# A change to a kernel

A Trainium2 kernel in Tile. Each change is traced through the code before it is run; then its result is given, and at the end why.

## The inputs

From the reference program:

~~~python
D_MODEL = 1024
BATCH = 1
SEQ = 256
DEPTH = 2
MEM_LEN = 256
RNN_WIDTH = D_MODEL
RNN_BLOCKS = 4
RNN_BLOCK = RNN_WIDTH // RNN_BLOCKS
CONV_WIDTH = 4
LRU_C = 8.0
HEAD_DIM = 64
N_Q_HEADS = D_MODEL // HEAD_DIM
N_KV_HEADS = 2
GROUP = N_Q_HEADS // N_KV_HEADS
ATTN_WIDTH = N_Q_HEADS * HEAD_DIM
KV_WIDTH = N_KV_HEADS * HEAD_DIM
WINDOW = 128
BLOCK = 128
ROPE_THETA = 500000.0
ROT_DIM = HEAD_DIM // 4
IN_COLS = 2 * RNN_WIDTH + ATTN_WIDTH + 2 * KV_WIDTH + 2 * D_MODEL
CROSS_HEADS = 4
CROSS_HEAD_DIM = D_MODEL // CROSS_HEADS
CROSS_WIDTH = CROSS_HEADS * CROSS_HEAD_DIM
D_FF = -(-8 * D_MODEL // (3 * 256)) * 256
LN_EPS = 1e-5
DEEPNORM_ALPHA = (2 * DEPTH) ** 0.25
DEEPNORM_BETA = (8 * DEPTH) ** -0.25
NEG_INF = -1e30
D_ATTN = 512
ATTN_HEADS = 4
ATTN_QK_DIM = 64
ATTN_V_DIM = 128
Q_BLOCK = 128
REL_BUCKETS = 32
REL_MAX_DISTANCE = 128
SUBLN_EPS = 1e-5
D_HYENA = 512
HYENA_ORDER = 2
HYENA_SHORT_CONV = 3
N_DIRS = 2
FILTER_BANDS = 16
FILTER_WIDTH = 64
def setup_inputs(seed=0):
    out = dict(first_inputs(seed))
    for name, value in second_inputs(seed + 1).items():
        if name != "x":
            out[name + "_2"] = value
    return out
def setup_inputs(seed=0):
    import zlib
    import numpy as np
    out = dict(_drawn_inputs(seed))
    spreads = {}
    factors = {'conv_b': 2.744,
     'b_rg': 64.0,
     'b_ig': 57.977,
     'sinks': 8.0,
     'conv_b_2': 8.0,
     'flt_b1_2': 6.696,
     'flt_b2_2': 6.033,
     'flt_b3_2': 4.144,
     'flt_freq_2': 8.0}
    for name, (base, spread) in spreads.items():
        noise = np.random.default_rng([zlib.crc32(name.encode()), seed]).standard_normal(out[name].shape)
        drawn = base * np.exp(spread * noise) if base else spread * noise
        out[name] = __import__('jax').numpy.asarray(drawn.astype(out[name].dtype))
    for name, factor in factors.items():
        out[name] = (out[name] * factor).astype(out[name].dtype)
    return out
~~~

## The kernel

This version passes the check below. Parts that the changes do not touch are left out, as marked.

~~~python
import math
from types import SimpleNamespace
from contextlib import ExitStack
import numpy as np
import concourse.bass as bass
import concourse.tile as tile
from concourse import mybir
from concourse.masks import make_identity
from concourse._compat import with_exitstack
F32 = mybir.dt.float32
F32R = mybir.dt.float32r
AF = mybir.ActivationFunctionType
ALU = mybir.AluOpType
AX = mybir.AxisListType.X
PSUM = bass.MemoryType.PSUM
P = 128
D = 1024
KD = D // P
S = 256
TB = S // P
DEPTH = 2
D_FF = 2816
ALPHA = (2 * DEPTH) ** 0.25
LN_EPS = 1e-5
NEG = -1e30
MAGIC = 12582912.0
TWO_PI_A = 6.28125
TWO_PI_B = float(np.float32(0.0019350051879882812))
TWO_PI_C = 2.0 * math.pi - TWO_PI_A - TWO_PI_B
PI_LIM = 3.1415925
MAN = dict(engines={mybir.EngineType.PE, mybir.EngineType.SP})
NW = 3
NSLOT = 33
NTMP = 6
NKEEP = 5
L_LN = 2700.0
L_TX = 0.0
# ... lines 38 to 72 left out
class Chunk:
    def __init__(self, srcs, a, b, by_col, fns, hold=False):
        self.srcs, self.a, self.b, self.by_col, self.fns, self.hold = srcs, a, b, by_col, fns, hold
        self.raw = None
class Co:
    def __init__(self, gen, ready):
        self.gen, self.ready, self.done, self.done_t = gen, ready, False, 0.0
class Net:
    def __init__(self, ctx, tc, a):
        self.tc, self.nc, self.a = tc, tc.nc, a
        self.const = ctx.enter_context(tc.tile_pool(name="const", bufs=1))
        self.wraw = ctx.enter_context(tc.tile_pool(name="wraw", bufs=2))
        self.wspl = ctx.enter_context(tc.tile_pool(name="wspl", bufs=NW))
        self.slots = ctx.enter_context(tc.tile_pool(name="slots", bufs=NSLOT))
        self.sm = ctx.enter_context(tc.tile_pool(name="sm", bufs=2))
        self.ps = ctx.enter_context(tc.tile_pool(name="ps", bufs=4, space=PSUM))
        self.pa = ctx.enter_context(tc.tile_pool(name="pa", bufs=4, space=PSUM))
        self.dr = ctx.enter_context(tc.tile_pool(name="dr", bufs=1, space=bass.MemoryType.DRAM))
        self.n = 0
        self.t = 0.0
        self.chains, self.bg = [], []
        nc = self.nc
        self.ident = self.const.tile([P, P], F32, name="ident")
        make_identity(nc, self.ident)
        self.mhalf = self.const.tile([P, 4], F32, name="mhalf")
        nc.vector.memset(self.mhalf, -0.5)
    def spawn(self, gen, bg=False):
        co = Co(gen, self.t)
        (self.bg if bg else self.chains).append(co)
        return co
    def advance(self, co, pool):
        try:
            lat = next(co.gen)
            co.ready = self.t + (lat or 0.0)
        except StopIteration as e:
            co.done, co.done_t = True, self.t + (e.value or 0.0)
            pool.remove(co)
    def pump(self):
        while True:
            due = [c for c in self.chains if c.ready <= self.t]
            if not due:
                return
            self.advance(due[0], self.chains)
    def idle(self, until=None):
        for c in self.bg:
            if c.ready <= self.t:
                self.advance(c, self.bg)
                return
        nxt = [c.ready for c in self.chains + self.bg if c.ready > self.t]
        if until is not None:
            nxt.append(until)
        self.t = max(self.t, min(nxt))
    def wait(self, co):
        while not co.done:
            if any(c.ready <= self.t for c in self.chains):
                self.pump()
            elif co in self.bg and co.ready <= self.t:
                self.advance(co, self.bg)
            else:
                self.idle()
        while self.t < co.done_t:
            if any(c.ready <= self.t for c in self.chains):
                self.pump()
            else:
                self.idle(co.done_t)
    def run_stream(self, gen):
        items, halves = [], []
        state = {"end": False}
        def pull():
            while not state["end"]:
                try:
                    it = next(gen)
                except StopIteration:
                    state["end"] = True
                    return
                items.append(it)
                if isinstance(it, Chunk):
                    halves.extend([(it, 0), (it, 1)])
                    return
        dma_next, split_next = 0, 0
        chunks = []
        def dma_one():
            nonlocal dma_next
            while len(halves) // 2 <= dma_next and not state["end"]:
                pull()
            if dma_next >= len(halves) // 2:
                return
            c = halves[2 * dma_next][0]
            c.raw = self.wraw.tile([P, c.a, c.b], F32, tag="raw", name=self.nm("raw"))
            for sel, s in c.srcs:
                self.nc.sync.dma_start(c.raw if sel is None else c.raw[:, sel, :], s)
            dma_next += 1
        def split_one():
# ... lines 166 to 175 left out
            hi = self.wspl.tile([P] + shape, F32R, tag="wh", name=self.nm("wh"))
            lo = self.wspl.tile([P] + shape, F32R, tag="wl", name=self.nm("wl"))
# ... lines 178 to 207 left out
    def nm(self, s):
        self.n += 1
        return f"{s}_{self.n}"
    def slot(self, name, shape, dt=F32):
        return self.slots.tile([P] + list(shape), dt, tag="slot", name=self.nm(name))
    def hl(self, name, shape):
        return self.slot(name + "h", shape, F32R), self.slot(name + "l", shape, F32R)
    def fmt(self, name, n=2, dt=F32):
        return [self.slot(name, [4, S], dt) for _ in range(n)]
    def fmhl(self, name, n=2):
        return self.fmt(name + "h", n, F32R), self.fmt(name + "l", n, F32R)
    @staticmethod
    def pr(t, j):
        return t[j // 2][:, (j % 2) * 2:(j % 2) * 2 + 2, :]
    @staticmethod
    def ch(t, k):
        return t[k // 4][:, k % 4, :]
    def ch2(self, t, k, s=slice(None)):
        return self.ch(t[0], k)[:, s], self.ch(t[1], k)[:, s]
    def pr2(self, t, j):
        return self.pr(t[0], j), self.pr(t[1], j)
    def pst(self, shape, name="ps"):
        t = self.ps.tile([P, 512], F32, tag="ps", name=self.nm(name))
        return self.view(t, shape)
    def pch(self, shape, name="pc"):
        t = self.pa.tile([P, 512], F32, tag="pa", name=self.nm(name))
        return self.view(t, shape)
    def tmp(self, shape, name="s", dt=F32):
        t = self.sm.tile([P, 520], dt, tag="tmp", name=self.nm(name), bufs=NTMP)
        return self.view(t, shape)
    def keep(self, shape, name="s", dt=F32):
        t = self.sm.tile([P, 512], dt, tag="keep", name=self.nm(name), bufs=NKEEP)
        return self.view(t, shape)
    def tiny(self, n, name="t"):
        t = self.sm.tile([P, 16], F32, tag="tiny", name=self.nm(name), bufs=16)
        return t[:, :n]
    @staticmethod
    def view(t, shape):
        n = 1
        for s in shape:
            n *= s
        ap = t[:, :n]
        if len(shape) == 1:
            return ap
        if len(shape) == 2:
            return ap.rearrange("p (a b) -> p a b", a=shape[0])
        return ap.rearrange("p (a b c) -> p a b c", a=shape[0], b=shape[1])
    def split(self, hi, lo, src):
        self.nc.scalar.activation(hi, src, AF.Copy)
        self.nc.vector.tensor_tensor(lo, src, hi.bitcast(F32), op=ALU.subtract)
    def mm(self, out, l, r, start, stop):
        n = 1
        for d in out.shape[1:]:
            n *= d
        if l.dtype == F32R:
            self.t += n / 2.4 * (1 if n >= 256 else 4)
        else:
            self.t += n / 2.4 * (2 if l.shape[0] <= 64 else 4)
        self.nc.tensor.matmul(out, lhsT=l, rhs=r, start=start, stop=stop)
    def mm3(self, out, l, r, first, last):
        lh, ll = l
        rh, rl = r
        self.mm(out, lh, rh, first, False)
        self.mm(out, lh, rl, False, False)
        self.mm(out, ll, rh, False, last)
    def tr(self, out, in_):
        k = in_.shape[0]
        self.t += 107
        self.nc.tensor.transpose(out, in_, self.ident[:k, :k])
    def fm(self, w, c0, ncols, x, evac, kc=KD):
        step = 2048 // kc
        nm = step // 2 // P
        for c in range(c0, c0 + ncols, step):
            box = {}
            def half(h, wh, wl, c=c, box=box):
                xx = x()
                for i in range(h * nm, h * nm + nm):
                    o = (i - h * nm) * P
                    if i % 2 == 0:
                        box["ps"] = self.pst([2, S], "fm")
                    ps = box["ps"]
                    for k in range(kc):
                        if k == 4:
                            self.pump()
                        self.mm3(ps[:, i % 2, :], (wh[:, k, o:o + P], wl[:, k, o:o + P]),
                                 self.ch2(xx, k), k == 0, k == kc - 1)
                    if i % 2 == 1:
                        evac(((c - c0) + (i // 2) * 256) // 256, ps)
            yield Chunk([(None, w[:, c:c + step].rearrange("(k p) f -> p k f", p=P))], kc, step,
                        True, [lambda wh, wl, f=half: f(0, wh, wl),
                               lambda wh, wl, f=half: f(1, wh, wl)])
    def tm(self, w, c0, ncols, x, evac):
        for c in range(c0, c0 + ncols, 256):
# ... lines 301 to 303 left out
            def part(h, tb, wt, ps):
                xx = x()
                t = slice(tb * P, tb * P + P)
                for k in range(4):
                    g = h * 4 + k
                    self.mm3(ps, self.ch2(xx, g, t), (wt[0][:, k, :], wt[1][:, k, :]),
                             g == 0, g == KD - 1)
            def first(wh, wl, box=box, last=last, part=part):
                box["ps"] = [self.pch([256], "tm") for _ in range(TB)]
                box["w"] = wh, wl
                part(0, 0, (wh, wl), box["ps"][0])
                if not last:
                    self.pump()
                    part(0, 1, (wh, wl), box["ps"][1])
            def second(wh, wl, box=box, last=last, part=part, ci=ci):
                part(1, 0, (wh, wl), box["ps"][0])
                evac(ci, 0, box["ps"][0])
                self.pump()
                if last:
                    part(0, 1, box["w"], box["ps"][1])
                part(1, 1, (wh, wl), box["ps"][1])
                evac(ci, 1, box["ps"][1])
            yield Chunk([(None, w[:, c:c + 256].rearrange("(k p) f -> p k f", p=P))], KD, 256,
                        False, [first, second], hold=last)
    def rstd(self, out, ss, scale, eps):
        if scale == 1.0:
            self.nc.vector.tensor_scalar(out, ss, eps, None, op0=ALU.add)
        else:
            self.nc.vector.tensor_scalar(out, ss, scale, eps, op0=ALU.mult, op1=ALU.add)
        n = out.shape[-1]
        self.nc.gpsimd.tensor_tensor(out, out, self.mhalf[:, :n], op=ALU.pow)
# ... lines 335 to 357 left out
    def load_x(self, src, name):
        ts = []
        for tb in range(TB):
            t = self.slot(name, [D])
            self.nc.sync.dma_start(t, src[tb * P:(tb + 1) * P, :])
            ts.append(t)
        return ts
    VEC1 = ["conv_w", "conv_b", "b_rg", "b_ig", "lru_lambda", "ln1_g", "ln1_b", "ln2_g", "ln2_b",
            "ln3_g", "ln3_b"]
    def load_common(self):
# ... lines 368 to 380 left out
        self.rope = self.const.tile([P, TB, 16], F32, name="rope")
        nc.gpsimd.dma_start(self.rope, a["c_rope"].rearrange("(b p) f -> p b f", p=P))
        self.mask = self.const.tile([P, S], F32, name="mask")
        nc.gpsimd.dma_start(self.mask, a["c_mask"])
        self.sink = self.const.tile([P, DEPTH * 16], F32, name="sink")
        nc.gpsimd.dma_start(self.sink, a["sinks"].rearrange("l h -> (l h)")[None, :]
                            .to_broadcast([P, DEPTH * 16]))
    def load_vecs(self):
        nc = self.nc
        self.v1, self.rates = [], []
        for l in range(DEPTH):
            ps = self.pch([self.nrows1], "vt")
            self.tr(ps, self.rows1[:self.nrows1, l, :])
            v = self.const.tile([P, self.nrows1], F32, name=f"v1_{l}")
            nc.vector.tensor_copy(v, ps)
            self.v1.append(v)
            self.rates.append(self.decay_rates(l))
    def vec1(self, l, nme):
        o, n = self.off1[nme]
        return self.v1[l][:, o:o + n]
    def decay_rates(self, l):
        nc = self.nc
        lam = self.vec1(l, "lru_lambda")
        st = self.const.tile([P, 4, 8], F32, name=f"rates_{l}")
# ... lines 405 to 414 left out
    def ln_evac(self, t, h, n=256):
        nc = self.nc
        st = {}
        def f(c, tb, ps):
            if c == 0 and tb == 0:
                for b in range(TB):
                    st[b] = self.sm.tile([P, D // n, 6], F32, tag="bst", name=self.nm("bst"))
# ... lines 422 to 435 left out
        return f
    def ln_co(self, l, i, t, hT, last=False):
        nc, a = self.nc, self.a
        gb = [self.slot("gb", [D]) for _ in range(2)]
        for j, s in enumerate((f"ln{i}_g", f"ln{i}_b")):
            nc.gpsimd.dma_start(gb[j], a[s][l:l + 1, :].to_broadcast([P, D]))
        if not last:
            yield L_LN
            yield from self.to_fm(t, hT, (self.vec1(l, f"ln{i}_g"), self.vec1(l, f"ln{i}_b")))
        eng = nc.vector if last else nc.gpsimd
        for tb in range(TB):
            eng.tensor_tensor(t[tb], t[tb], gb[0], op=ALU.mult)
            eng.tensor_tensor(t[tb], t[tb], gb[1], op=ALU.add)
# ... lines 449 to 472 left out
        ps = self.pch([2, S], "kt")
# ... lines 474 to 488 left out
        while not all(c.done for c in cos):
            yield 2000
        return 1500
    def swa_run(self, l, s, kv):
# ... lines 493 to 495 left out
        for tb in (1, 0):
# ... lines 497 to 500 left out
            for r0 in range(0, 4, nh):
# ... lines 502 to 508 left out
                for e in range(2):
# ... lines 510 to 514 left out
                    tt = self.sm.tile([P, 4, 4], F32, tag="sst", name=self.nm("sst"), bufs=6)
# ... lines 516 to 552 left out
    def conv4(self, l, s):
# ... lines 554 to 567 left out
        def ev(j, ps):
            xp = self.sm.tile([P, 2, S + 4], F32, tag="xp", name=self.nm("xp"), bufs=2)
            nc.gpsimd.memset(xp[:, :, 0:3], 0.0)
            nc.scalar.activation(xp[:, :, 3:S + 3], ps, AF.Copy)
            s.conv = self.spawn(co(j, xp))
# ... lines 573 to 632 left out
    def act_proj(self, w, c0, x, func, s, name):
        def ev(j, ps):
            if j == 0:
                setattr(s, name, self.fmt(name))
            self.nc.scalar.activation(self.pr(getattr(s, name), j), ps, func)
        return self.fm(w, c0, 1024, x, ev)
    def merge(self, wa, wb, xa, xb, s, kc):
        nc = self.nc
        def ev1(j, ps):
            x = self.pr(s.sa, j)
            nc.vector.tensor_tensor(x, x, ps, op=ALU.mult)
        yield from self.fm(wa, 0, 1024, xa, ev1, kc=kc)
        def ev2(j, ps):
            if j == 0:
                s.mg = self.fmhl("mg")
            x = self.pr(s.sb, j)
            nc.vector.tensor_tensor(x, x, ps, op=ALU.mult)
            nc.vector.tensor_tensor(x, x, self.pr(s.sa, j), op=ALU.add)
            self.split(*self.pr2(s.mg, j), x)
        yield from self.fm(wb, 0, 1024, xb, ev2, kc=kc)
    def mixer(self, l, s):
# ... lines 654 to 656 left out
        def evq(c, tb, ps):
            if c == 0 and tb == 0:
                s.q = [self.slot("q", [D]) for _ in range(TB)]
                kvt = self.slot("kv", [2, TB, 256])
                s.kv, s.kT = kvt[:, 0], kvt[:, 1]
            dst = s.kv[:, tb, :] if c == 4 else s.q[tb][:, c * 256:c * 256 + 256]
            nc.scalar.activation(dst, ps, AF.Copy)
        yield from self.tm(w, 2048, 1280, x, evq)
        def start():
            if l == 0:
                self.load_vecs()
            s.xc = self.fmt("xc")
            s.swa = self.spawn(self.swa_co(l, s))
# ... lines 670 to 672 left out
        def pre():
            self.wait(s.conv)
            s.r, s.ig = self.fmt("r"), self.fmt("ig")
        yield pre
        yield from self.gates(l, s)
        def post():
            s.rnn = self.spawn(self.rnn_co(l, s))
        yield post
        yield from self.act_proj(w, 4352, x, AF.Sigmoid, s, "sa")
        yield from self.act_proj(w, 3328, x, AF.Sigmoid, s, "sb")
        yield lambda: self.wait(s.swa)
        def xb():
            return s.yr
        m = self.merge(a["w_br_attn"][l], a["w_br_rnn"][l], lambda: s.ya, xb, s, KD)
        n = 0
        for it in m:
            if n == 4:
                yield lambda: self.wait(s.rnn)
            n += 1
            yield it
        yield from self.out_proj(a["w_out"][l], lambda: s.mg, s)
    def out_proj(self, w, x, s):
        def begin():
            s.t = [self.slot("t", [D]) for _ in range(TB)]
        yield begin
        yield from self.tm(w, 0, 1024, x, self.ln_evac(lambda: s.t, lambda: s.h))
    def ln_start(self, l, i, s, last=False):
        def f():
            s.hT = None if last else self.fmhl(f"h{i}")
            s.ln = self.spawn(self.ln_co(l, i, s.t, s.hT, last))
            s.h = s.t
        return f
    def cross_k(self, l, s):
        def ev(j, ps):
            if j == 0:
                s.K = self.fmhl("ck")
            self.split(*self.pr2(s.K, j), ps)
        return self.fm(self.a["ckv_w"][l], 0, 1024, lambda: self.memT, ev)
    def cross_v(self, l, s):
        def ev(c, tb, ps):
            if c == 0 and tb == 0:
                s.V = [self.hl("cv", [D]) for _ in range(TB)]
            sl = slice(c * 256, c * 256 + 256)
            self.split(s.V[tb][0][:, sl], s.V[tb][1][:, sl], ps)
        return self.tm(self.a["ckv_w"][l], 1024, 1024, lambda: self.memT, ev)
    def cross_co(self, s, hp):
        nc = self.nc
        q, K = s.cq, s.K
        pt = self.hl("cp", [4, S])
        st = []
        yield 1500 * hp
        for tb in range(TB):
            t = slice(tb * P, (tb + 1) * P)
            ps = self.pch([2, S], "cs")
            for j in range(2):
                for d in range(2):
                    c = (hp * 2 + j) * 2 + d
                    self.mm3(ps[:, j, :], self.ch2(q, c, t), self.ch2(K, c), d == 0, d == 1)
            tt = self.sm.tile([P, 2, 2], F32, tag="cst2", name=self.nm("cst2"), bufs=4)
            m, dn = tt[:, 0, :], tt[:, 1, :]
            nc.vector.reduce_max(m, ps, axis=AX)
            nc.vector.tensor_scalar(m, m, -0.0625, None, op0=ALU.mult)
            sc = self.keep([2, S], "cse")
            for j in range(2):
                nc.scalar.activation(sc[:, j, :], ps[:, j, :], AF.Exp, bias=m[:, j:j + 1],
                                     scale=0.0625, accum_out=dn[:, j:j + 1])
            st.append((sc, dn))
            yield 1000
        yield 1000
        for sc, dn in st:
            nc.vector.reciprocal(dn, dn)
            for j in range(2):
                nc.vector.tensor_scalar(sc[:, j, :], sc[:, j, :], dn[:, j:j + 1], None,
                                        op0=ALU.mult)
        yield 2000
        for tb in range(TB):
            sc = st[tb][0]
            pp = self.pch([4, P], "cpt")
            for j in range(2):
                for kb in range(TB):
                    self.tr(pp[:, j * 2 + kb, :], sc[:, j, kb * P:(kb + 1) * P])
            t = slice(tb * P, (tb + 1) * P)
            self.split(pt[0][:, :, t], pt[1][:, :, t], pp)
            yield 800
        s.pts[hp] = pt
        return 1500
    def cross_out(self, s):
        s.o = self.fmhl("co")
        for hd in range(4):
            pt = s.pts[hd // 2]
            ps = self.pch([2, S], "cov")
            for d in range(2):
                c = hd * 2 + d
                cs = slice(c * P, (c + 1) * P)
                for kb in range(TB):
                    i = (hd % 2) * 2 + kb
                    self.mm3(ps[:, d, :], (s.V[kb][0][:, cs], s.V[kb][1][:, cs]),
                             (pt[0][:, i, :], pt[1][:, i, :]), kb == 0, kb == 1)
            self.split(*self.pr2(s.o, hd), ps)
            self.pump()
    def ffn(self, l, s):
        nc, a = self.nc, self.a
        wi, wo = a["ffn_wi"][l], a["ffn_wo"][l]
        n = D_FF // 256
        xs = {}
        pss = {}
        def begin():
            s.acc = [[self.pch([512], "ff") for _ in range(2)] for _ in range(TB)]
            s.t = [self.slot("t", [D]) for _ in range(TB)]
            s.fx = s.hT
        def act(j):
            g = self.tmp([2, S], "silu")
            nc.scalar.activation(g, pss[j, 0], AF.Silu)
            nc.vector.tensor_tensor(g, g, pss[j, 1], op=ALU.mult)
            xs[j] = self.keep([2, S], "ah", F32R), self.keep([2, S], "al", F32R)
            self.split(*xs[j], g)
        def up(j):
            for i, c in enumerate((j * 256, D_FF + j * 256)):
                def ev(_, ps, i=i):
                    pss[j, i] = ps
                    if i == 1:
                        act(j)
                yield from self.fm(wi, c, 256, lambda: s.fx, ev)
        ev_ln = self.ln_evac(lambda: s.t, lambda: s.h, 512)
        def down(j):
            box = {}
            last = j == n - 1
            def part(k, tb, w):
                t = slice(tb * P, (tb + 1) * P)
                x = xs[j]
                for c in range(2):
                    sl = slice(c * 512, c * 512 + 512)
                    self.mm3(s.acc[tb][c], (x[0][:, k, t], x[1][:, k, t]),
                             (w[0][:, 0, sl], w[1][:, 0, sl]),
                             j == 0 and k == 0, j == n - 1 and k == 1)
            def first(wh, wl):
                box["w"] = wh, wl
                part(0, 0, (wh, wl))
                if not last:
                    part(0, 1, (wh, wl))
            def second(wh, wl):
                part(1, 0, (wh, wl))
                if last:
                    for c in range(2):
                        ev_ln(c, 0, s.acc[0][c])
                    part(0, 1, box["w"])
                part(1, 1, (wh, wl))
                if last:
                    for c in range(2):
                        ev_ln(c, 1, s.acc[1][c])
            yield Chunk([(None, wo[j * 256:(j + 1) * 256, :].rearrange("(k p) f -> p k f", p=P))],
                        2, D, False, [first, second], hold=last)
        yield begin
        for j in range(n):
            yield from up(j)
            if j:
                yield from down(j - 1)
        yield from down(n - 1)
    def mem_co(self, mem):
        yield 3000
        yield from self.to_fm(mem, self.memT)
    def block1(self, s):
        nc, a = self.nc, self.a
        def begin():
            self.load_common()
            s.h = self.load_x(a["x"][0], "x")
            s.hT = self.fmhl("xT")
            for _ in self.to_fm(s.h, s.hT):
                pass
            mem = self.load_x(a["mem"][0], "mem")
            self.memT = self.fmhl("memT")
            s.mem = self.spawn(self.mem_co(mem))
            if self.both:
                self.load_block2()
        begin()
        nxt = SimpleNamespace()
        for l in range(DEPTH):
            last = l == DEPTH - 1
            yield from self.mixer(l, s)
            yield self.ln_start(l, 1, s)
# ... lines 853 to 860 left out
            def kin(nxt=nxt):
                s.K = nxt.K
                self.wait(s.ln)
            yield kin
            def evq(j, ps):
                if j == 0:
                    s.cq = self.fmhl("cq")
                self.split(*self.pr2(s.cq, j), ps)
            yield from self.fm(a["cq_w"][l], 0, 1024, lambda: s.hT, evq)
            def soft():
                s.pts = {}
                s.cos = [self.spawn(self.cross_co(s, hp)) for hp in range(2)]
            yield soft
            if last and self.both:
                def fil():
                    self.begin_filters()
                    self.start_filter(0)
                yield fil
            elif self.both:
                yield self.block2_vecs
            yield from v1
            def outc(nxt=nxt):
                s.V = nxt.V
                for c in s.cos:
                    self.wait(c)
                self.cross_out(s)
            yield outc
            yield from self.out_proj(a["co_w"][l], lambda: s.o, s)
            yield self.ln_start(l, 2, s)
            kg = []
            if not last:
                nxt = SimpleNamespace()
                kg = list(self.cross_k(l + 1, nxt))
                yield from kg[:2]
            yield lambda: self.wait(s.ln)
            yield from self.ffn(l, s)
            yield self.ln_start(l, 3, s, last)
            if not last:
                yield from kg[2:]
            yield lambda: self.wait(s.ln)
    def load_block2(self):
        nc, a = self.nc, self.a
        mlp = self.slot("mlp", [1024])
        rows = self.slot("rows", [DEPTH, P])
        for o, cnt, s in (
                (0, 8, a["pre_norm_2"].rearrange("l (c p) -> c l p", p=P)),
                (8, 36, a["conv_w_2"].rearrange("l k (c p) -> (k c) l p", p=P)),
                (44, 12, a["conv_b_2"].rearrange("l (c p) -> c l p", p=P))):
            nc.gpsimd.dma_start(rows[o:o + cnt, :, :], s)
        fr = mlp[:4, 768:768 + DEPTH * 64].rearrange("p (l d) -> p l d", d=64)
        for j, s in enumerate(("flt_b1_2", "flt_b2_2", "flt_b3_2", "flt_freq_2")):
            nc.gpsimd.dma_start(fr[j:j + 1, :, :], a[s][None, :, :])
        self.nt = self.const.tile([P, TB + 1], F32, name="nt")
        nc.gpsimd.dma_start(self.nt, a["c_nt"])
        self.zT = mlp[:33, 0:S]
        nc.gpsimd.dma_start(self.zT, a["c_z"])
        self.fw = mlp[:64, S:S + DEPTH * 3 * 64].rearrange("p (a b) -> p a b", b=64)
        for l in range(DEPTH):
            for j, s in enumerate(("flt_w1_2", "flt_w2_2", "flt_w3_2")):
                kk = 33 if j == 0 else 64
                nc.gpsimd.dma_start(self.fw[:kk, l * 3 + j, :], a[s][l])
        self.rows2 = rows, fr
    def block2_vecs(self):
# ... lines 924 to 926 left out
        for l in range(DEPTH):
            ps = self.pch([56], "vt")
            self.tr(ps, rows[0:56, l, :])
            v = self.const.tile([P, 56], F32, name=f"v2_{l}")
            nc.vector.tensor_copy(v, ps)
            self.v2.append(v)
            ps = self.pch([4], "ft")
            self.tr(ps[:64, :], fr[:, l, :])
            f = self.const.tile([64, 4], F32, name=f"fv_{l}")
            nc.vector.tensor_copy(f, ps[:64, :])
            self.fv.append(f)
        self.a3 = [None] * DEPTH
        self.mlp = [self.spawn(self.mlp_co(l)) for l in range(DEPTH)]
    def load_dft(self):
        nc, a = self.nc, self.a
        raw = self.slot("dft", [TB, 512])
        nc.gpsimd.dma_start(raw, a["c_fwd"].rearrange("(b p) f -> p b f", p=P))
        self.fwd = self.hl("fwd", [TB, 512])
        self.split(*self.fwd, raw)
        raw = self.tmp([2, S], "dfti")
        nc.gpsimd.dma_start(raw, a["c_inv"].rearrange("(b p) f -> p b f", p=P))
        inv = self.slot("inv", [2, 2, S], F32R)
        self.invb = inv[:, 0], inv[:, 1]
        self.split(*self.invb, raw)
    def inv(self, fc, t=slice(None)):
        if fc < 2:
            return self.fwd[0][:, fc, 0:S][:, t], self.fwd[1][:, fc, 0:S][:, t]
        return self.invb[0][:, fc - 2, t], self.invb[1][:, fc - 2, t]
    def load_bias(self):
        nc, a = self.nc, self.a
        oh = self.tmp([512], "oh")[:32, :]
        nc.gpsimd.dma_start(oh, a["c_bucket"])
        rb = self.tiny(4, "rb")[:32]
        nc.gpsimd.dma_start(rb, a["rel_bias_2"])
        rbx = self.tmp([4, P], "rbx")[:32]
        nc.vector.tensor_copy(rbx, rb[:, :, None].to_broadcast([32, 4, P]))
        flat = self.dr.tile([4, (P + 1) * 512], F32, name="scr")
        for hp in range(2):
            vec = self.slot("vec", [2, 512])
            for j in range(2):
                ps = self.pch([512], "vec")
                nc.tensor.matmul(ps, lhsT=rbx[:, hp * 2 + j, :], rhs=oh, start=True, stop=True)
                nc.vector.tensor_copy(vec[:, j, :], ps)
            nc.gpsimd.dma_start(
                flat[hp * 2:hp * 2 + 2, :P * 512].rearrange("h (p r) -> p h r", r=512), vec)
        self.bias = []
        for hp in range(2):
            b = self.slot("bias", [2, 384])
            src = flat[hp * 2:hp * 2 + 2, 127:127 + P * 511].rearrange("h (p r) -> p h r", r=511)
            nc.gpsimd.dma_start(b, src[:, :, 0:384])
            self.bias.append(b)
    def mlp_co(self, l):
        nc, a = self.nc, self.a
        fv = self.fv[l]
        yield 2000 * l
        x = self.zT
        for j in range(3):
            kk = 33 if j == 0 else 64
            ps = self.pch([S], "fl")[:64, :]
            nc.tensor.matmul(ps, lhsT=self.fw[:kk, l * 3 + j, :], rhs=x, start=True, stop=True)
            g = self.tmp([2, S], "fa")[:64]
            arg, n = g[:, 0, :], g[:, 1, :]
            ts, stt = nc.vector.tensor_scalar, nc.vector.scalar_tensor_tensor
# ... lines 990 to 995 left out
            if j == 2:
                x = self.const.tile([64, S], F32, name=f"a3_{l}")
# ... lines 998 to 1002 left out
    def filter_piece(self, l, o, R0, res):
        nc, a = self.nc, self.a
        hf = [self.slot("hfb", [TB, 512]) for _ in range(2)]
        for d in range(2):
            c = (d * 2 + o) * 512
            wo = self.tmp([512], "fwo")[:64, :]
            nc.gpsimd.dma_start(wo, a["flt_w_out_2"][l][:, c:c + 512])
            dl = self.tmp([512], "fdl")
            nc.gpsimd.dma_start(dl, a["flt_deltas_2"][l:l + 1, c:c + 512].to_broadcast([P, 512]))
            nc.scalar.activation(dl, dl, AF.Abs)
            for tb in range(TB):
                nc.scalar.activation(hf[d][:, tb, :], dl, AF.Exp, scale=self.nt[:, tb:tb + 1])
                ps = self.pch([512], "fh")
                self.mm(ps, self.a3[l][:, tb * P:(tb + 1) * P], wo, True, True)
                nc.vector.tensor_tensor(hf[d][:, tb, :], ps, hf[d][:, tb, :], op=ALU.mult)
            yield 1500
        f, b = hf
        nc.vector.memset(b[0:1, 0, :], 0.0)
        fb = self.tmp([512], "fb")[0:1, :]
        nc.gpsimd.dma_start(fb, a["flt_bias_2"][l, o:o + 1, :])
        nc.vector.tensor_tensor(f[0:1, 0, :], f[0:1, 0, :], fb, op=ALU.add)
        E = self.hl("fe", [TB, 512])
        O = self.hl("fo", [TB, 512])
        for tb in range(TB):
            tmp = self.tmp([512], "ft")
            nc.vector.tensor_tensor(tmp, f[:, tb, :], b[:, tb, :], op=ALU.add)
            self.split(E[0][:, tb, :], E[1][:, tb, :], tmp)
            nc.vector.tensor_tensor(f[:, tb, :], f[:, tb, :], b[:, tb, :], op=ALU.subtract)
            self.split(O[0][:, tb, :], O[1][:, tb, :], f[:, tb, :])
        yield 5000
        Pt, Qt = self.slot("P", [2, 512]), self.slot("Q", [2, 512])
        R = R0[:, o, :]
        def dft(fc, src):
            ps = self.pch([512], "fd")
            cs = slice(fc * P, (fc + 1) * P)
            for tb in range(TB):
                self.mm3(ps, (self.fwd[0][:, tb, cs], self.fwd[1][:, tb, cs]),
                         (src[0][:, tb, :], src[1][:, tb, :]), tb == 0, tb == 1)
            return ps
        for fc in range(2):
            s = self.nt[:, 2:3] if fc == 0 else 1.0 / 256.0
            nc.scalar.activation(Pt[:, fc, :], dft(fc, E), AF.Copy, scale=s)
            yield 0
            nc.scalar.activation(Qt[:, fc, :], dft(2 + fc, O), AF.Copy, scale=s)
            yield 0
        nc.vector.memset(Qt[0:1, 0, :], 0.0)
        nc.vector.tensor_copy(R, Pt[:, 0, :])
        nc.scalar.activation(R[0:1, :], dft(2, E)[0:1, :], AF.Copy, scale=1.0 / 512.0)
        res[o] = Pt, Qt, R
    def spectrum(self, u, flt, box):
        nc = self.nc
        Pt, Qt, R0 = flt
        YA, YB = self.hl("YA", [2, 512]), self.hl("YB", [2, 512])
        tt = nc.vector.tensor_tensor
        for fc in range(2):
            pss = []
            for part in (fc, 2 + fc):
                ps = self.pch([512], "dft")
                cs = slice(part * P, (part + 1) * P)
                for tb in range(TB):
                    self.mm3(ps, (self.fwd[0][:, tb, cs], self.fwd[1][:, tb, cs]),
                             (u[0][:, tb, :], u[1][:, tb, :]), tb == 0, tb == 1)
                pss.append(ps)
            A, B = pss
            t = [self.tmp([512], "cx") for _ in range(4)]
            R = R0 if fc == 0 else Pt[:, 1, :]
            tt(t[0], A, Pt[:, fc, :], op=ALU.mult)
# ... lines 1070 to 1077 left out
        def get(fc, s=slice(None)):
            y = YA if fc < 2 else YB
            return y[0][:, fc % 2, s], y[1][:, fc % 2, s]
        box.Y = get
        yield 4000
    def diff_setup(self, l, za):
        nc, a = self.nc, self.a
        li = 0.8 - 0.6 * math.exp(-0.3 * l)
        lv = self.tmp([4, 64], "lamv")
        for j, s in enumerate(("lam_q1_2", "lam_k1_2", "lam_q2_2", "lam_k2_2")):
            nc.gpsimd.dma_start(lv[:, j, :], a[s][l:l + 1, :].to_broadcast([P, 64]))
        lm = self.sm.tile([P, 4], F32, tag="lam", name=self.nm("lam"), bufs=1)
        for j in range(2):
# ... lines 1091 to 1103 left out
    def diff_co(self, s, tb):
# ... lines 1105 to 1110 left out
        for hp in range(2):
# ... lines 1112 to 1116 left out
            st = self.sm.tile([P, 2, 2, 2], F32, tag="cst", name=self.nm("cst"), bufs=4)
# ... lines 1118 to 1160 left out
        ss = self.tiny(4, "oss")
        jk = self.tmp([4, 128], "jk")
        for h in range(4):
            nc.scalar.activation(jk[:, h, :], po[:, h, :], AF.Square, accum_out=ss[:, h:h + 1])
# ... lines 1165 to 1171 left out
        yield 4500
        pt = self.pch([4, P], "yt")
        for h in range(4):
            self.tr(pt[:, h, :], y[:, h, :])
        self.split(s.ya[0][0][:, :, t], s.ya[1][0][:, :, t], pt)
        return 1500
    def conv3(self, l, s):
        nc = self.nc
        def co(j, up):
            v2 = self.v2[l]
            yield 800
            for i in range(2):
                c = j * 2 + i
                d = self.ch(s.uc, c)
                nc.vector.tensor_scalar(d, up[:, i, 0:S], v2[:, 8 + c:9 + c],
                                        v2[:, 44 + c:45 + c], op0=ALU.mult, op1=ALU.add)
                for k in range(1, 3):
                    nc.vector.scalar_tensor_tensor(
                        d, up[:, i, k:k + S], v2[:, 8 + k * 12 + c:9 + k * 12 + c], d,
                        op0=ALU.mult, op1=ALU.add)
                yield 1000
        def ev(j, ps):
            if j % 2 == 0:
                if j == 0:
                    s.uc = []
                s.uc.append(self.slot("uc", [4, S]))
            up = self.sm.tile([P, 2, S + 4], F32, tag="xp", name=self.nm("up"), bufs=2)
            nc.gpsimd.memset(up[:, :, 0:1], 0.0)
            nc.gpsimd.memset(up[:, :, S + 1:S + 2], 0.0)
            nc.scalar.activation(up[:, :, 1:S + 1], ps, AF.Copy)
            s.conv = self.spawn(co(j, up))
            if j == 3:
                s.hy = self.spawn(self.hyena_co(s, s.conv))
        return ev
    def hyena_co(self, s, conv):
        nc = self.nc
        while not conv.done:
            yield 1300
        yield 2000
        def to_tm(src, tb):
            ps = self.pch([512], "ut")
            for c in range(4):
                self.tr(ps[:, c * P:(c + 1) * P], src[:, c, tb * P:(tb + 1) * P])
            return ps
        hv = self.hl("hv", [TB, 512])
        for tb in range(TB):
            self.split(hv[0][:, tb, :], hv[1][:, tb, :], to_tm(s.uc[0], tb))
        yield 500
        x1 = self.slot("x1", [TB, 512])
        for tb in range(TB):
            nc.scalar.activation(x1[:, tb, :], to_tm(s.uc[1], tb), AF.Copy)
        yield 1000
        box = SimpleNamespace()
        yield from self.spectrum(hv, s.flt[0], box)
        z = self.hl("z", [TB, 512])
        for tb in range(TB):
            ps = self.pch([512], "c1")
            for fc in range(4):
                self.mm3(ps, self.inv(fc, slice(tb * P, (tb + 1) * P)), box.Y(fc), fc == 0, fc == 3)
            zt = self.tmp([512], "zt")
            nc.vector.tensor_tensor(zt, ps, x1[:, tb, :], op=ALU.mult)
            self.split(z[0][:, tb, :], z[1][:, tb, :], zt)
        yield 2500
        yield from self.spectrum(z, s.flt[1], box)
        while not s.gate_done:
            yield 2000
        s.yh = [self.slot("yhh", [4, S], F32R)], [self.slot("yhl", [4, S], F32R)]
        x2 = s.uc[2]
        for cp in range(2):
            ps = self.pch([2, S], "c2")
            for j in range(2):
                cs = slice((cp * 2 + j) * P, (cp * 2 + j + 1) * P)
# ... lines 1244 to 1250 left out
    def pre_co(self, l, s):
        nc = self.nc
        xn = [self.slot("xn", [D]) for _ in range(TB)]
        s.hT = self.fmhl("n2")
        for tb in range(TB):
            ss = self.tiny(1, "ss")
            nc.scalar.activation(xn[tb], s.x[tb], AF.Square, accum_out=ss)
            rs = self.tiny(1, "rs")
            self.rstd(rs, ss, 1.0 / D, 1e-6)
            nc.vector.tensor_scalar(xn[tb], s.x[tb], rs, None, op0=ALU.mult)
        yield 4000
        yield from self.to_fm(xn, s.hT, (self.v2[l][:, 0:8], None))
    def layer2(self, l, s, out):
        nc, a = self.nc, self.a
        w = a["w_in_2"][l]
        x = lambda: s.hT
        def start():
            s.gate_done = False
            s.flt = self.flt[l]
            self.wait(self.spawn(self.pre_co(l, s)))
        yield start
        yield from self.fm(w, 2048, 1536, x, self.conv3(l, s))
        def evqk(j, ps):
            if j == 0:
                s.qk = self.fmt("qk")
            nc.scalar.activation(self.pr(s.qk, j), ps, AF.Copy)
        yield from self.fm(w, 0, 1024, x, evqk)
        def evv(c, tb, ps):
            if c == 0 and tb == 0:
                s.v, s.za = self.slot("v", [TB, 512]), self.slot("za", [TB, 512])
            sl = slice((c % 2) * 256, (c % 2) * 256 + 256)
            if c < 2:
                nc.scalar.activation(s.v[:, tb, sl], ps, AF.Copy)
            else:
                nc.scalar.activation(s.za[:, tb, sl], ps, AF.Silu)
        yield from self.tm(w, 1024, 1024, x, evv)
        def attn():
            s.lm = self.diff_setup(l, s.za)
            s.ya = [self.slot("ya2h", [4, S], F32R)], [self.slot("ya2l", [4, S], F32R)]
            s.at = [self.spawn(self.diff_co(s, tb)) for tb in range(TB)]
        yield attn
        def evz(j, ps):
            zz = self.tmp([2, S], "zz")
            sl = slice(j * 2, j * 2 + 2)
            nc.scalar.activation(zz, ps, AF.Silu)
            nc.vector.tensor_tensor(s.uc[2][:, sl, :], s.uc[2][:, sl, :], zz, op=ALU.mult)
            s.gate_done = j == 1
        yield from self.fm(w, 3584, 512, x, evz)
        yield from self.act_proj(w, 4096, x, AF.Sigmoid, s, "sa")
        yield from self.act_proj(w, 5120, x, AF.Sigmoid, s, "sb")
        def wait_at():
            for c in s.at:
                self.wait(c)
        yield wait_at
        m = self.merge(a["w_pa_2"][l], a["w_ph_2"][l], lambda: s.ya, lambda: s.yh, s, 4)
        n = 0
        for it in m:
            if n == 2:
                yield lambda: self.wait(s.hy)
            n += 1
            yield it
        def begin():
            s.pn = self.slot("pn", [D])
            nc.gpsimd.dma_start(s.pn, a["post_norm_2"][l:l + 1, :].to_broadcast([P, D]))
            s.ss = [self.sm.tile([P, 4], F32, tag="pss", name=self.nm("pss")) for _ in range(TB)]
            s.xo = [self.slot("xo", [D]) for _ in range(TB)]
        yield begin
        def evo(c, tb, ps):
            sl = slice(c * 256, c * 256 + 256)
            xo = s.xo[tb]
            jk = self.tmp([256], "jk2")
            nc.scalar.activation(jk, ps, AF.Square, accum_out=s.ss[tb][:, c:c + 1])
            nc.vector.tensor_tensor(xo[:, sl], ps, s.pn[:, sl], op=ALU.mult)
            if c == 3:
# ... lines 1325 to 1327 left out
                for c2 in range(2):
                    s2 = slice(c2 * 512, c2 * 512 + 512)
                    nc.vector.scalar_tensor_tensor(xo[:, s2], xo[:, s2], sm, s.x[tb][:, s2],
                                                   op0=ALU.mult, op1=ALU.add)
                    if out is not None:
                        nc.sync.dma_start(out[tb * P:(tb + 1) * P, s2], xo[:, s2])
                if tb == 1:
                    s.x = s.xo
        yield from self.tm(a["w_out_2"][l], 0, 1024, lambda: s.mg, evo)
    def begin_filters(self):
        self.load_dft()
        self.flt = [{}, {}]
        self.fco = []
        for l in range(DEPTH):
            self.fco.append([])
    def start_filter(self, l):
        R0 = self.slot("R", [2, 512])
        for o in range(2):
            self.fco[l].append(self.spawn(self.filter_piece(l, o, R0, self.flt[l]), bg=True))
    def finish_filter(self, l):
        for c in self.fco[l]:
            self.wait(c)
    def block2(self, s, out):
        def begin():
            if not self.both:
                self.load_block2()
                self.block2_vecs()
                for c in self.mlp:
                    self.wait(c)
                self.begin_filters()
                self.start_filter(0)
            self.load_bias()
            s.x = s.h
        yield begin
        for l in range(DEPTH):
            def fin(l=l):
                self.finish_filter(l)
                if l == 0:
                    self.start_filter(1)
            yield fin
            yield from self.layer2(l, s, out if l == DEPTH - 1 else None)
    def build(self, what, out):
        self.both = what == 3
        s = SimpleNamespace()
        def stream():
            if what & 1:
                yield from self.block1(s)
            else:
                s.h = self.load_x(self.a["x"][0], "x")
            if what & 2:
                yield from self.block2(s, out)
            else:
                def fin():
                    for tb in range(TB):
                        self.nc.sync.dma_start(out[tb * P:(tb + 1) * P, :], s.h[tb])
                yield fin
        with self.tc.manual_schedule(**MAN):
            self.run_stream(stream())
@with_exitstack
def net_kernel(ctx: ExitStack, tc: tile.TileContext, a: dict, out: bass.AP):
    Net(ctx, tc, a).build(3, out[0])
_OUT = (1, 256, 1024)
def kernel(**inputs):
    import concourse.bacc as _bacc
    import concourse.tile as _tile
    from concourse.bass_utils import run_bass_kernel_spmd as _run
    nc = _bacc.Bacc("TRN2", target_bir_lowering=False, num_devices=1)
    arrays, args = {}, {}
    for name, v in list(inputs.items()) + list(shape_constants().items()):
        v = np.ascontiguousarray(v)
        arrays[f"in_{name}_dram"] = v
        args[name] = nc.dram_tensor(f"in_{name}_dram", v.shape, mybir.dt.from_np(v.dtype),
                                    kind="ExternalInput").ap()
    out = nc.dram_tensor("out_0_dram", _OUT, F32, kind="ExternalOutput").ap()
# ... lines 1402 to 1406 left out
~~~

## The check

Each version is built for the chip and then run in the instruction-level simulator with its race detector on. The run must end, and the outputs must be finite and agree with the reference within bounds. A version can fail by a data race, a semaphore race, a deadlock, NaN or inf, wrong values, a read of memory that it has not written, or a refusal by the build. The simulator fills memory that was never written with NaN and refuses most reads of bytes that still belong to an earlier tile. Tile gives a tile its slot at its first write; tiles of one tag take their slots in the order in which the code first writes them, while other ready work may be reordered; a deadlock over slots is found when the kernel is built. The race detector takes semaphore waits and drains, with what follows from them, as order. Queue order serves between TensorE's matmuls and transposes, except in the row-tile case below; on another engine it does not order a compute instruction's write after an earlier compute instruction's read, whatever the distance. It also counts as data races, when nothing orders them, two engines on one PSUM bank and 32-partition quadrant, reads included; two matmuls from different row tiles of one tiling mode into one bank and quadrant; and two Pool instructions in which different Q7 cores both read or both write the same 16 partitions, the cores being counted from each operand's start partition. A wait on an engine's compute instruction covers its earlier compute instructions. Most reads of SBUF or PSUM bytes last written under another tensor's name are refused, padding included.

## Change 1, to the kernel above

~~~diff
--- before.py
+++ after.py
@@ -871,12 +871,7 @@
                 s.pts = {}
                 s.cos = [self.spawn(self.cross_co(s, hp)) for hp in range(2)]
             yield soft
-            if last and self.both:
-                def fil():
-                    self.begin_filters()
-                    self.start_filter(0)
-                yield fil
-            elif self.both:
+            if not last and self.both:
                 yield self.block2_vecs
             yield from v1
             def outc(nxt=nxt):
@@ -884,6 +879,9 @@
                 for c in s.cos:
                     self.wait(c)
                 self.cross_out(s)
+                if last and self.both:
+                    self.begin_filters()
+                    self.start_filter(0, 0)
             yield outc
             yield from self.out_proj(a["co_w"][l], lambda: s.o, s)
             yield self.ln_start(l, 2, s)
@@ -893,6 +891,8 @@
                 kg = list(self.cross_k(l + 1, nxt))
                 yield from kg[:2]
             yield lambda: self.wait(s.ln)
+            if last and self.both:
+                yield lambda: self.spawn(self.prep_co())
             yield from self.ffn(l, s)
             yield self.ln_start(l, 3, s, last)
             if not last:
@@ -958,17 +958,14 @@
         nc.gpsimd.dma_start(oh, a["c_bucket"])
         rb = self.tiny(4, "rb")[:32]
         nc.gpsimd.dma_start(rb, a["rel_bias_2"])
-        rbx = self.tmp([4, P], "rbx")[:32]
-        nc.vector.tensor_copy(rbx, rb[:, :, None].to_broadcast([32, 4, P]))
+        yield 4000
+        ps = self.pch([512], "vec")[:4, :]
+        self.mm(ps, rb, oh, True, True)
+        vec = self.tmp([512], "vec")[:4, :]
+        nc.vector.tensor_copy(vec, ps)
         flat = self.dr.tile([4, (P + 1) * 512], F32, name="scr")
-        for hp in range(2):
-            vec = self.slot("vec", [2, 512])
-            for j in range(2):
-                ps = self.pch([512], "vec")
-                nc.tensor.matmul(ps, lhsT=rbx[:, hp * 2 + j, :], rhs=oh, start=True, stop=True)
-                nc.vector.tensor_copy(vec[:, j, :], ps)
-            nc.gpsimd.dma_start(
-                flat[hp * 2:hp * 2 + 2, :P * 512].rearrange("h (p r) -> p h r", r=512), vec)
+        nc.gpsimd.dma_start(flat[:, :P * 512].rearrange("h (p r) -> h p r", r=512),
+                            vec[:, None, :].to_broadcast([4, P, 512]))
         self.bias = []
         for hp in range(2):
             b = self.slot("bias", [2, 384])
@@ -1017,6 +1014,7 @@
                 nc.vector.tensor_tensor(hf[d][:, tb, :], ps, hf[d][:, tb, :], op=ALU.mult)
             yield 1500
         f, b = hf
+        yield 1500
         nc.vector.memset(b[0:1, 0, :], 0.0)
         fb = self.tmp([512], "fb")[0:1, :]
         nc.gpsimd.dma_start(fb, a["flt_bias_2"][l, o:o + 1, :])
@@ -1029,7 +1027,10 @@
             self.split(E[0][:, tb, :], E[1][:, tb, :], tmp)
             nc.vector.tensor_tensor(f[:, tb, :], f[:, tb, :], b[:, tb, :], op=ALU.subtract)
             self.split(O[0][:, tb, :], O[1][:, tb, :], f[:, tb, :])
-        yield 5000
+        self.fdft[l].append(self.spawn(self.filter_dft(o, E, O, R0, res), bg=True))
+    def filter_dft(self, o, E, O, R0, res):
+        nc = self.nc
+        yield 6000
         Pt, Qt = self.slot("P", [2, 512]), self.slot("Q", [2, 512])
         R = R0[:, o, :]
         def dft(fc, src):
@@ -1217,6 +1218,8 @@
         for tb in range(TB):
             self.split(hv[0][:, tb, :], hv[1][:, tb, :], to_tm(s.uc[0], tb))
         yield 500
+        while not s.flt_done:
+            yield 1000
         x1 = self.slot("x1", [TB, 512])
         for tb in range(TB):
             nc.scalar.activation(x1[:, tb, :], to_tm(s.uc[1], tb), AF.Copy)
@@ -1265,11 +1268,15 @@
         w = a["w_in_2"][l]
         x = lambda: s.hT
         def start():
-            s.gate_done = False
+            s.gate_done = s.flt_done = False
             s.flt = self.flt[l]
             self.wait(self.spawn(self.pre_co(l, s)))
         yield start
         yield from self.fm(w, 2048, 1536, x, self.conv3(l, s))
+        def flt():
+            self.finish_filter(l)
+            s.flt_done = True
+        yield flt
         def evqk(j, ps):
             if j == 0:
                 s.qk = self.fmt("qk")
@@ -1337,16 +1344,23 @@
     def begin_filters(self):
         self.load_dft()
         self.flt = [{}, {}]
-        self.fco = []
-        for l in range(DEPTH):
-            self.fco.append([])
-    def start_filter(self, l):
-        R0 = self.slot("R", [2, 512])
-        for o in range(2):
-            self.fco[l].append(self.spawn(self.filter_piece(l, o, R0, self.flt[l]), bg=True))
+        self.fco = [[], []]
+        self.fdft = [[], []]
+        self.fR = [None, None]
+    def start_filter(self, l, o):
+        if o == 0:
+            self.fR[l] = self.slot("R", [2, 512])
+        self.fco[l].append(self.spawn(self.filter_piece(l, o, self.fR[l], self.flt[l])))
     def finish_filter(self, l):
         for c in self.fco[l]:
             self.wait(c)
+        for c in self.fdft[l]:
+            self.wait(c)
+    def prep_co(self):
+        yield from self.load_bias()
+        for l, o in ((0, 1), (1, 0), (1, 1)):
+            self.start_filter(l, o)
+            yield 20000
     def block2(self, s, out):
         def begin():
             if not self.both:
@@ -1355,16 +1369,11 @@
                 for c in self.mlp:
                     self.wait(c)
                 self.begin_filters()
-                self.start_filter(0)
-            self.load_bias()
+                self.start_filter(0, 0)
+                self.spawn(self.prep_co())
             s.x = s.h
         yield begin
         for l in range(DEPTH):
-            def fin(l=l):
-                self.finish_filter(l)
-                if l == 0:
-                    self.start_filter(1)
-            yield fin
             yield from self.layer2(l, s, out if l == DEPTH - 1 else None)
     def build(self, what, out):
         self.both = what == 3
~~~

### Trace

1. Hunks in order.
 - `soft`: the `fil` step goes; `block2_vecs` stays for the non-last layer.
 - `outc`: last layer now calls `begin_filters()` and `start_filter(0, 0)` (tags `slot`, `tmp`, `pa`).
 - Before the last `ffn`: spawns `prep_co` on `chains`.
 - `load_bias`: becomes a generator. One matmul into a `pa` tile `[4, 512]`, one `tmp` copy, one broadcast DMA to `flat`.
 - `filter_piece`: one more yield; its DFT half moves to `filter_dft`, spawned `bg=True`.
 - `hyena_co`: polls `s.flt_done` before `x1`.
 - `layer2`: sets `flt_done`, calls `finish_filter(l)` after the conv columns.
 - Filter control: `fdft`, `fR`, per-piece `start_filter`, `prep_co`.
 - `block2`: drops the early `finish_filter` and `load_bias()`.

2. `start_filter(0, 0)` in `outc`. Do its operands exist? `filter_piece` reads `self.a3[l]`, filled by `mlp_co`, spawned by `block2_vecs` in layer 0, a whole FFN earlier (some `mlp_co` lines are left out). `self.nt` comes from `load_block2`, and `self.fwd` is made by `load_dft` just before. The piece's `fh` tiles fall in `out_proj`, where `tm` holds at most two `pa` tiles (`box["ps"]`, TB = 2). Of four `pa` banks two remain, and each `fh` is drained by a vector multiply that waits on nothing later on PE. This place closes.

3. New `load_bias`. `lhsT=rb` is `[32, 4]`, `rhs=oh` is `[32, 512]`, so the output is 4 partitions by 512 fp32, one 2 KiB bank, in line with the Trainium skill's page on PSUM. `vec` is `[4, 512]`, fully copied from that output.
 The DMA repeats a source (step 0), and names each of 4 × 128 × 512 destination elements once. The read-back's largest index per head is 127 + 127·511 + 383 = 65,407, below 65,536, so all of it is written. Legal.

4. Could `finish_filter(0)` run before `prep_co` has appended piece (0,1)? One 256-column `fm` chunk costs 2 × 8 × 3 matmuls of 256/2.4 ≈ 107 ns, about 5.1 µs. One `j` of the FFN is two such chunks plus a `down` of 24 matmuls of 512 columns (about 5.1 µs). Eleven of them make about 169 µs, while `prep_co` needs about 45 µs. All four pieces are started inside the FFN, and `finish_filter` waits `fco` before it walks `fdft`. The bookkeeping holds. It also means that three pieces issue PE work while the FFN is running.

5. Which `pa` banks does the FFN hold? `begin` says `s.acc = [[self.pch([512], "ff") for _ in range(2)] for _ in range(TB)]`: four tiles of tag `pa`. The pool is `name="pa", bufs=4`. Tile gives the slot at first write, so the question is when `acc` is first written and when it is released.
 - The order is `up(0)`, `up(1)`, `down(0)`, `up(2)`, `down(1)`, ...
 - `down(0)` writes `acc[0][0]`, `acc[0][1]` by `part(0, 0, ...)`, then `acc[1][0]`, `acc[1][1]` by `part(0, 1, ...)`: all four banks.
 - They stay live until `ev_ln` with `j == n - 1`, that is `down(10)`.
 From `down(0)` to `down(10)` no `pa` bank is free.

6. Does `prep_co`'s early work fit before `down(0)`? Call the spawn time 0.
 - `half` pumps at `k == 4`, with `nm` = 1, so at about 1.3, 3.8, 6.4, 9.0 µs and on.
 - By the pump at 1.3 µs: the DMAs of `load_bias`, then `yield 4000`, ready by 5.3.
 - By the pump at 6.4 µs: `vec` matmul (about 0.4 µs), then `start_filter(0, 1)`, then `yield 20000`, so ready by about 26.8.
 - The same pump runs piece (0,1) for `d = 0`: two `fh` tiles, about 0.43 µs each. `d = 1` comes one or two pumps later.
 - `up(0)` and `up(1)` end near 20.5 + 2.1 = 22.6 µs.
 `vec` and the four `fh` tiles of (0,1) are therefore all issued before `down(0)`, with `pa` empty apart from them. This part is harmless, and a check stopping here would pass the change.

7. The third trip of `prep_co`, piece (1,0). It is ready by about 26.8 µs. `down(0)` runs from about 22.6 to 27.7 µs and contains no `pump`, so the next pump is in `up(2)`, near 29 µs. There `start_filter(1, 0)` spawns on `chains` (no `bg=True` any more), and the same `pump` loop advances it at once:
 `ps = self.pch([512], "fh")` and `self.mm(ps, self.a3[l][...], wo, True, True)`.
 This is a fifth `pa` tile while `acc` holds four. Its slot can come only from the release of an `acc` tile, after `ev_ln` reads it, after the matmuls of `down(10)`.

8. Can another order rescue it? `build` enters `manual_schedule(**MAN)` with `engines={PE, SP}`, so PE instructions keep code order. The `fh` matmul precedes `down(1)` to `down(10)` on PE. It waits for a bank that only those later PE instructions can free. The reordering that Tile may do on other engines does not help, as the missing events are PE matmuls. The Trainium skill's page on the tensor engine likewise has matmuls in program order, only weight loads being pulled ahead.

9. Is the timing margin thin? `prep_co` would have to finish the `fh` matmuls of (1,0) and of (1,1) before about 22.6 µs. The first starts no earlier than 4 + 20 = 24 µs after the spawn, and the second 20 µs later again. The unprinted lines of `run_stream` decide when chunks are split, yet `self.t` advances by printed PE costs. The FFN has about 140 µs left, so the pieces cannot slip past `down(10)` either.

10. Why the old order escaped this: pieces were `bg=True`, advanced only from `idle`, and `idle` is reached only from `wait`. No `wait` is called in the printed FFN. The new `filter_dft` keeps that protection; `filter_piece` lost it.

11. Remaining places. `slot` pressure in the FFN: `hT` 4, `h` 2, `t` 2, `fwd` 2, `inv` 1, `bias` 2, up to 6 for a half-done (0,0), `E`/`O` 12 for the others and `hf` 2 come to 33 of 33, tight but not over. `hyena_co` polling `flt_done` is released by the `flt` step, which waits only on filter coroutines. No race is seen in the moved reads, since Tile orders them by tile.

12. Weighing: the tight `slot` count is not a fault by itself. The `pa` cycle of steps 5 to 8 holds on any schedule that keeps PE order, and it arises while slots are being assigned. The forecast is a deadlock over the `pa` slots, found when the kernel is built: the first `fh` matmul of piece (1,0) against the four FFN accumulators.

Verdict before the run: it deadlocks (chance of passing: 4 in 100).

### Result

The version deadlocked.

~~~text
DeadlockException: Deadlock detected!
Tile up_1712_12539 (needed by I-12540, InstMemset from kernel.py::1200) is waiting for a slot of tag 'xp' of pool 'sm' (bufs=2); all of that tag's slots are held by up_1697_12400, up_1704_12469.
Tile fh_1445_10663 (needed by I-10664, InstMatmult from kernel.py::266) is waiting for a slot of tag 'pa' of pool 'pa' (bufs=4); all of that tag's slots are held by ff_1376_10300, ff_1377_10301, ff_1378_10302, ff_1379_10303.
Tile wh_1448_10695 (needed by I-10697, InstActivation from kernel.py::256) is waiting for a slot of tag 'wh' of pool 'wspl' (bufs=3); all of that tag's slots are held by wh_1433_10616, wh_1435_10632, wh_1438_10650.
Tile raw_1450_10699 (needed by I-10700, InstDMACopy from kernel.py::163) is waiting for a slot of tag 'raw' of pool 'wraw' (bufs=2); all of that tag's slots are held by raw_1429_10583, raw_1437_10636.
If the tiles on a line above must be live at the same time, raise bufs= for their tag or give some of them another tag.
  line 1411, in kernel: with _tile.TileContext(nc) as tc:
~~~

## Trying a fix

Steps 5 to 8 found it: `fh_1445_10663` needs a `pa` bank while `ff_1376_10300` to `ff_1379_10303` hold all four. Filter and bias matmuls should take `ps`, where the FFN holds at most two. The `flt` step should also finish both layers' DFTs, because kept `E`/`O` tiles press on `NSLOT`.

~~~diff
--- before.py
+++ after.py
@@ -960,5 +960,5 @@
         nc.gpsimd.dma_start(rb, a["rel_bias_2"])
         yield 4000
-        ps = self.pch([512], "vec")[:4, :]
+        ps = self.pst([512], "vec")[:4, :]
         self.mm(ps, rb, oh, True, True)
         vec = self.tmp([512], "vec")[:4, :]
@@ -1010,5 +1010,5 @@
             for tb in range(TB):
                 nc.scalar.activation(hf[d][:, tb, :], dl, AF.Exp, scale=self.nt[:, tb:tb + 1])
-                ps = self.pch([512], "fh")
+                ps = self.pst([512], "fh")
                 self.mm(ps, self.a3[l][:, tb * P:(tb + 1) * P], wo, True, True)
                 nc.vector.tensor_tensor(hf[d][:, tb, :], ps, hf[d][:, tb, :], op=ALU.mult)
@@ -1275,5 +1275,6 @@
         yield from self.fm(w, 2048, 1536, x, self.conv3(l, s))
         def flt():
-            self.finish_filter(l)
+            for i in range(l, DEPTH):
+                self.finish_filter(i)
             s.flt_done = True
         yield flt
~~~

At a pump in the FFN, two `ps` tiles at most await later matmuls, so two banks serve `fh` and its evacuation needs no later PE work. The main risk is `slot`: the four pieces' `E` and `O` take 16, and about 32 or 33 of 33 are live while the DFTs finish in `flt`. Afterwards the filters take ten instead of thirteen. The count rests partly on left-out lines, so a second deadlock stays possible. Chance of passing: 70 in 100.

The patched version passed the check.

The pass confirms that moving `fh` to `ps` cures the cycle; the patched version was not run on a chip. The `vec` and `flt` hunks were not run alone. The message lists no `slot` wait, so the `flt` loop answers a guess resting partly on left-out lines. It adds order that the fault does not need and gives up layer 1's DFTs overlapping layer 0's later work. Speed was not timed.

## Why change 1 failed

The rule that decides the case is the tag's slot count, from the code and the message, with PE kept in code order by `MAN`: a matmul cannot take a bank that only later PE matmuls lead to releasing.

Before the change `fh` came from `pa` too, but its pieces were `bg=True`, and the printed FFN calls neither `wait` nor `idle`.

On a chip. The build stops while the instructions are being ordered, so no program exists and nothing reaches a chip.

The trace in hindsight. The forecast was right, by the right cause. Steps 5 and 8 decided it, with the fifth tile that step 7 names.

Step 4 is false in "All four pieces are started inside the FFN": three are, since (0,0) starts in `outc`.

Step 10 is false in "advanced only from `idle`": `wait` also runs `self.advance(co, self.bg)` when `co` is in `bg`. Its conclusion stands, as the printed FFN calls neither.

Step 7 is likely false in "the next pump is in `up(2)`". From `wh_1438_10650` to `fh_1445_10663` the ids leave no room for the twelve matmuls that precede that pump, so a pump in the left-out lines of `run_stream` likely came first. The cycle is the same, as `down(0)` had already written the four accumulators.

The patched version shows that `slot` pressure and the `flt_done` poll of step 11 are no fault in it. It confirms neither the count of 33 nor that the `flt` loop was needed.

To carry over. When a coroutine moves from background to one that `pump` may advance, list the PSUM tiles held open at each pump point it can now reach. If a held accumulation fills its tag and PE keeps code order, one more tile of that tag cannot get a slot when its matmul stands before the end of that accumulation.
